# A change to a kernel

A Trainium2 kernel in raw Bass. Each change is traced through the code before it is run; then its result is given, and at the end why.

## The inputs

From the reference program:

~~~python
D_MODEL = 1024
BATCH = 1
SEQ = 256
DEPTH = 4
N_MIXERS = 3
N_A = (DEPTH + 2) // 3
N_B = (DEPTH + 1) // 3
N_C = DEPTH // 3
ATTN_GROUPS = ((128, 1), (512, 4), (2048, 16))
N_GROUPS = len(ATTN_GROUPS)
HEADS_PER_GROUP = 16
HEAD_DIM = 64
ROT_DIM = HEAD_DIM // 4
ROPE_THETA = 500000.0
QKV_WIDTH = 3 * N_GROUPS * HEADS_PER_GROUP * HEAD_DIM
ATTN_OUT_WIDTH = HEADS_PER_GROUP * HEAD_DIM
SC_WIDTH = 3
CONF_CONV_WIDTH = 31
FFN_DIM = 2816
FFN_CONV_WIDTH = 3
EPS_RMS = 1e-6
EPS_LN = 1e-5
NEG_INF = -1e30
DEPTH_2 = 1
N_META = 16
A_HEADS = 4
A_DK = 64
A_DV = 2 * A_DK
B_HEADS = 4
B_DQ = 128
B_DC = 256
B_DV = 128
IDX_HEADS = 8
IDX_DIM = 64
IDX_TOPK_MAX = 256
REL_BUCKETS = 32
REL_MAX_DIST = 128
N_BIAS_HEADS = A_HEADS + B_HEADS
D_FF = 2816
Q_BLOCK = 128
EPS = 1e-6
A_SCALE = A_DK ** -0.5
B_SCALE = B_DC ** -0.5
N_IN = sum(IN_SIZES)
IN_SPLITS = [int(v) for v in np.cumsum(IN_SIZES)[:-1]]
D_MIX = A_HEADS * A_DV + B_HEADS * B_DV
_drawn_inputs = setup_inputs
def setup_inputs(seed=0):
    out = dict(first_inputs(seed))
    for name, value in second_inputs(seed + 1).items():
        if name != "x":
            out[name + "_2"] = value
    return out
def setup_inputs(seed=0):
    import zlib
    import numpy as np
    out = dict(_drawn_inputs(seed))
    spreads = {}
    factors = {'cc_b_pw1': 7.819,
     'cc_b_dw': 3.794,
     'cc_ln_b': 7.971,
     'cc_b_pw2': 4.695,
     'rel_bias_2': 5.611,
     'ffn1_norm_2': 8.0,
     'mix_norm_2': 7.46,
     'a_q_norm_2': 8.0,
     'a_k_norm_2': 8.0,
     'a_lambda_q2_2': 26.448,
     'a_lambda_k2_2': 22.84,
     'a_subln_2': 200.0,
     'b_kv_norm_2': 8.0,
     'b_q_norm_2': 8.0,
     'ffn2_norm_2': 23.109,
     'a_lambda_q1_2': 8.0,
     'a_lambda_k1_2': 8.0}
    for name, (base, spread) in spreads.items():
        noise = np.random.default_rng([zlib.crc32(name.encode()), seed]).standard_normal(out[name].shape)
        drawn = base * np.exp(spread * noise) if base else spread * noise
        out[name] = __import__('jax').numpy.asarray(drawn.astype(out[name].dtype))
    for name, factor in factors.items():
        out[name] = (out[name] * factor).astype(out[name].dtype)
    return out
~~~

## The kernel

This version passes the check below. Parts that the changes do not touch are left out, as marked.

~~~python
import math
from contextlib import ExitStack
import numpy as np
import concourse.bass as bass
from concourse import mybir
F32 = mybir.dt.float32
F32R = mybir.dt.float32r
BF16 = mybir.dt.bfloat16
I32 = mybir.dt.int32
ALU = mybir.AluOpType
ACT = mybir.ActivationFunctionType
AX = mybir.AxisListType.X
P = 128
SEQ = 256
META = 16
TW = SEQ + META
D = 1024
KD = D // P
FF = 2816
KF = FF // P
# ... lines 21 to 28 left out
HEADS = 16
HD = 64
UNIT = SEQ + 2 * HD
N_BIAS = 8
BUCKETS = 32
SKEW = 400
# ... lines 35 to 45 left out
C_MASK = C_CAUSAL + TW
C_END = C_MASK + 1024
def constants():
# ... lines 49 to 69 left out
    for par in range(2):
        at = C_MASK + par * 512
# ... lines 72 to 85 left out
    def __init__(self, kind, n, kts, src, c0=META, w=SEQ, gain=0, bias=None, scale=1.0, layer=0, no=0):
        self.kind, self.n, self.kts, self.src = kind, n, kts, src
        self.spb = len(kts)
        self.c0, self.w = c0, w
        self.gain, self.bias, self.scale, self.layer, self.no = gain, bias, scale, layer, no
        self.s0, self.off, self.base, self.before, self.prev, self.nxt = 0, 0, {}, None, None, None
# ... lines 92 to 115 left out
def build(nc, A, out):
    col, at = {}, 0
# ... lines 118 to 124 left out
    phases = []
# ... lines 126 to 142 left out
        kind = l % 3
# ... lines 144 to 188 left out
    for ph in phases:
        ph.s0 = s
        ph.off = int(ph.ko and previous is None and count["post"] > 0)
        ph.base = dict(count)
        ph.before = previous
# ... lines 194 to 208 left out
        ph.follows = None
        if ph.kind in ("add", "postnorm"):
# ... lines 211 to 215 left out
        if ph.kind in ("ffn_in", "swiglu"):
# ... lines 217 to 222 left out
        if ph.kind in ("attention", "sc_b", "cc_mid"):
            count["hid"] += KD
        if ph.kind in ("sc_b", "cc_mid"):
            count["hh"] += KD
        if ph.kind in ("ffn_in", "cc_in", "swiglu", "sc_b"):
            count["sc"] += 4 * ph.n
    norm = None
    for ph, after in zip(phases, phases[1:]):
        ph.follows, after.prior, ph.next = after.kind, ph, after
    for ph in phases:
        norm = ph if ph.kind == "prenorm" else norm
        ph.norm = norm
# ... lines 235 to 238 left out
    for prev, ph in zip(streams, streams[1:]):
        prev.nxt, ph.prev = ph, prev
    final = Phase("end", 0, [], None)
    final.base, final.before = count, previous
    n_par_loads = par_loads()
    with ExitStack() as ctx:
        def sb(name, shape, dt=F32):
            return ctx.enter_context(nc.sbuf_tensor(name, shape, dt))
        def sem(name):
            return ctx.enter_context(nc.semaphore(name))
# ... lines 249 to 251 left out
        rpre = sb("rpre", [P, TW])
# ... lines 253 to 255 left out
        base = nc.sbuf_base
        where = [base]
        def region(nbytes):
            at = where[0]
            where[0] += -(-nbytes // 32) * 32
            return at
        TILE = TW * 4
        R_A = region(2 * KD * TILE)
        R_M = region(2 * KD * TILE)
        R_H = region(2 * KF * TILE)
        R_Q = region(48 * SEQ * 4)
# ... lines 267 to 269 left out
        a_hi = put("a_hi", [P, KD, TW], R_A, F32R)
        a_lo = put("a_lo", [P, KD, TW], R_A + KD * TILE, F32R)
# ... lines 272 to 286 left out
        gained = [put(f"gained{j}", [P, 512], R_Q + at * D) for j, at in enumerate((36, 38, 28))]
# ... lines 288 to 290 left out
        m_stage = put("m_stage", [META, D], R_Q + 44 * D)
# ... lines 292 to 305 left out
        skew_stage = put("skew_stage", [N_BIAS, SKEW], R_Q + 14 * D + D // 2)
        hot = put("hot", [BUCKETS + 1, SKEW], R_Q + 8 * D + D // 2)
# ... lines 308 to 310 left out
        v_lat = [put(f"v_lat{k}", [P, 512], at) for k, at in enumerate((R_Q + 12 * TILE, R_Q + 14 * TILE, o2 + 8 * SEQ * 4))]
# ... lines 312 to 315 left out
        iw_row = put("iw_row", [P, SEQ], o2 + 8 * SEQ * 4 + 3072 + 6144 + 8192)
# ... lines 317 to 354 left out
        ps = ctx.enter_context(nc.psum_tensor("ps", [P, 8, 512], F32))
# ... lines 356 to 359 left out
        tile_done, drained_a, drained_b = sem("tile_done"), sem("drained_a"), sem("drained_b")
        x_landed, ident_landed, const_landed = sem("x_landed"), sem("ident_landed"), sem("const_landed")
        hot_landed = sem("hot_landed")
        h_first = sem("h_first")
        raw_first = sem("raw_first")
        par_landed, par_landed_pool = sem("par_landed"), sem("par_landed_pool")
# ... lines 366 to 373 stand in the diff
            sem("sq_ready"), sem("sum_done"), sem("std_ready"), sem("rpre_ready"), sem("ahi_ready"), sem("a_ready"))
        h_ready, osq_ready, obias_ready, hT_ready = sem("h_ready"), sem("osq_ready"), sem("obias_ready"), sem("hT_ready")
        scaled, rcol_done, rcol_ready = sem("scaled"), sem("rcol_done"), sem("rcol_ready")
        post_std, out_gained, turned = sem("post_std"), sem("out_gained"), sem("turned")
# ... lines 378 to 394 left out
        iw_ready, iw_turned, iw_copied = sem("iw_ready"), sem("iw_turned"), sem("iw_copied")
# ... lines 396 to 398 left out
        ik_landed, ik_cast, ik_lo, va_turned, va_copied = (
            sem("ik_landed"), sem("ik_cast"), sem("ik_lo"), sem("va_turned"), sem("va_copied"))
# ... lines 401 to 409 left out
        ql_done, ql_copied = sem("ql_done"), sem("ql_copied")
        gn_sq, gn_sum, gn_std, gn_out = sem("gn_sq"), sem("gn_sum"), sem("gn_std"), sem("gn_out")
        ix_done, ix_relu, ix_used = sem("ix_done"), sem("ix_relu"), sem("ix_used")
# ... lines 413 to 418 stand in the diff
            if ko:
                body(0, False)
            if n > lo + 1:
                with eng.Fori(lo, n - 1) as i:
                    body(i, False)
            body(n - 1, True)
        def slot_free(eng, ph, i, j):
# ... lines 426 to 428 left out
            if ph.off and isinstance(i, int) and (i, j) in ((0, 1), (1, 0)):
                eng.wait_ge(tile_done, ph.base["t"] - 2 * j)
                return
            if ph.kind == "out" and j >= 2:
                eng.wait_ge(mid_used, ph.base["mid"] + j - 1)
# ... lines 434 to 440 stand in the diff
            elif j == 0 and ph.spb == 2:
                eng.wait_ge(tile_done, i * 4 + (ph.base["t"] - 2))
            elif j == 0:
                eng.wait_ge(mid_used, i * 4 + ph.base["mid"])
            elif j == 4:
                eng.wait_ge(tile_done, i * 4 + (ph.base["t"] + 2))
            else:
                eng.wait_ge(mid_used, i * 4 + (ph.base["mid"] + {2: 1, 3: 2, 5: 3}[j]))
        def slab_after_two(ph):
            return (ph, 1, 0) if ph.n > 1 else (ph.nxt, 0, 0)
        def first_column(ph, i):
            return META if ph.kind == "z" or ph.kind == "heads" and i % 2 == 0 else 0
        def first_slab_from(ph):
            return {"attention": 1, "cc_mid": 1, "sc_b": 3, "ffn_in": 6}[ph.prior.kind]
        def row_max(dve, no, n, x):
            u0, at = 2 * HEADS * no, 2 * (n % 3) + x
# ... lines 457 to 459 left out
            dve.tensor_tensor_reduce(prob[:, at, 0:UNIT], ps[:, 4 + 2 * (n % 2) + x, 0:UNIT],
                                     maskb[:, (n % 2) * 512:(n % 2) * 512 + UNIT], -1.0, 3.0e38, ALU.add, ALU.min,
                                     nmax[:, at:at + 1]).then_inc(max_ready, 1)
        def row_exp(act, no, n, x):
            at = 2 * (n % 3) + x
            act.wait_ge(max_ready, 2 * HEADS * no + 2 * n + x + 1)
            act.activation(prob[:, at, 0:UNIT], prob[:, at, 0:UNIT], ACT.Exp, scale=-1.0, bias=nmax[:, at:at + 1],
                           accum_out=rsum[:, at:at + 1]).then_inc(exp_ready, 1)
        def normalise(dve, no, n, x):
            at, u = 2 * (n % 3) + x, 2 * HEADS * no + 2 * n + x + 1
            dve.wait_ge(exp_ready, u)
            dve.reciprocal(rinv[:, at:at + 1], rsum[:, at:at + 1]).then_inc(rinv_ready, 1)
            dve.wait_ge(rinv_ready, u)
            dve.tensor_scalar(prob[:, at, 0:UNIT], prob[:, at, 0:UNIT], rinv[:, at:at + 1], None, ALU.mult
# ... lines 474 to 484 left out
        def h_wait(eng, ph, k):
            b = ph.before
            if k % 4 < 2:
                eng.wait_ge(drained_a, b.base["da"] + 2 * (k // 4) + k % 2 + 1)
            else:
                eng.wait_ge(drained_b, b.base["db"] + 2 * (k // 4) + k % 2 + 1)
        def wide_view(t, n):
            return t[:].rearrange("p k c -> p (k c)")[:, 0:n * 512].rearrange("p (k c) -> p k c", c=512)
        def slab_view(t, ph, j, slot):
            if ph.kind in ("out", "v"):
                return wide_view(t[slot], ph.kts[j])
            if ph.kind == "ckv":
                return t[slot][:, :, 0:P]
            return t[slot][:, 0:ph.kts[j], :]
        KEYS = [META + P, TW]
        KT = [(0, META), (META, P), (META + P, P)]
# ... lines 501 to 515 left out
        ik_hi, ik_low = (put(f"ik_{part}", [P, KD, 72], R_H + (KF + KD + 9) * TILE + at * 2304, F32R)
                         for at, part in enumerate(("hi", "low")))
# ... lines 518 to 526 left out
        head_from = [META] * 4 + [0] * 4
# ... lines 528 to 545 left out
        def head_constants(dve, link):
# ... lines 547 to 549 left out
            dve.tensor_copy(spread8[:].rearrange("p t (m d) -> p (t m) d", m=2),
                            ident[0:8, 0:8].rearrange("p (n a) -> p n a", a=1).to_broadcast([8, 8, HD]))
# ... lines 552 to 556 left out
        def head_sums(pe, t):
            g, c = t // 4, head_from[t]
            pe.wait_ge(gn_sq, 3 + t)
            if t == 0:
                pe.wait_ge(drained_b, index_ready)
# ... lines 562 to 586 left out
            c = head_from[t]
            dve.wait_ge(head_spread, t + 1)
            dve.scalar_tensor_tensor(out=z[:, t, c:], in0=z[:, t, c:], scalar=head_gain[t], in1=ps[:, HEAD_BANK[t], 0:TW - c],
                                     op0=ALU.mult, op1=ALU.mult).then_inc(gn_out, 1)
# ... lines 591 to 597 stand in the diff
                pe.wait_ge(hot_landed, 16)
                pe.matmul(ps[0:N_BIAS, 2, 0:SKEW - 1], relb, hot[:, 0:SKEW - 1], start=True, stop=True).then_inc(rel_done, 1)
        def rel_copies(act, ph):
            if ph is rel_gap:
# ... lines 602 to 609 stand in the diff
            loaded[0] += 1
            act.activation(warm[:, loaded[0]:loaded[0] + 1], ident[:, 0:1], func)
        def unit(n):
            return (n % 8) // 4, n % 4
        SEL_STEPS = 2 + 2 * (TOPK // 8)
        SCORE_BANK = [4, 0, 2]
        B_heads = [ph for ph in phases if ph.kind == "heads"][0].base
        index_ready = B_heads["db"]
        def index_weights(pe):
            pe.wait_ge(iw_ready, 1)
            for q in range(2):
                mm = pe.transpose(ps[:, 7, 8 * q:8 * q + 8], iw_row[HD:HD + 8, q * P:(q + 1) * P], ident[HD:HD + 8, HD:HD + 8])
            mm.then_inc(iw_turned, 1)
        def index_scores(pe, n):
            q, head = n // 8, n % 8
            if n == 0:
                pe.wait_ge(drained_b, index_ready)
# ... lines 627 to 631 left out
            pe.matmul(ps[:, 6 + n % 2, 0:KEYS[q]], z[rows, 12 + head // 2, META + q * P:META + (q + 1) * P],
# ... lines 633 to 650 left out
        def select(dve, step):
            for q in range(2):
# ... lines 653 to 658 left out
                if step == 0:
                    dve.wait_ge(bias_landed, 32)
# ... lines 661 to 668 left out
        def latent_query(pe, n, B):
# ... lines 670 to 677 left out
            else:
                pe.wait_ge(drained_b, B["db"] + 4 + t - 2 + 1)
            pe.matmul(ps[:, 6 + n % 2, 0:SEQ], uk[:, t, (n % 2) * P:(n % 2 + 1) * P], z[:, 8 + t, META:TW],
# ... lines 681 to 703 left out
        def turn_values(pe, head, B):
# ... lines 705 to 709 left out
            else:
                pe.wait_ge(drained_b, B["db"] + 7 + head - 2)
# ... lines 712 to 722 left out
        def mix_scores(pe, n):
            q, head = unit(n)
            w, bank = KEYS[q], SCORE_BANK[n % 3]
            if n == 0:
                pe.wait_ge(bias_landed, 32)
# ... lines 728 to 775 left out
        def turned_copy(eng, n):
            q, _ = unit(n)
            eng.wait_ge(t2_done, n + 1)
            if n >= 2:
                eng.wait_ge(o2_done, n - 1)
# ... lines 781 to 883 left out
        def mix2_tensor(pe, B):
# ... lines 885 to 919 left out
            pe.wait_ge(drained_b, B["db"])
# ... lines 921 to 933 left out
        def load_params(eng, share, landed):
            row, n = 0, 0
            for name, rows in param_rows():
# ... lines 937 to 951 left out
                for dst, piece in pieces:
                    if n % 2 == share:
                        eng.dma_start(dst, piece).then_inc(landed, 16)
# ... lines 955 to 957 left out
        def _(sp):
# ... lines 959 to 974 left out
            for ph in phases:
                if not ph.n:
                    continue
                if ph.kind == "ckv":
                    sp.wait_ge(tile_done, ph.prev.base["t"])
# ... lines 980 to 984 left out
                def load(i, j):
                    src = ph.src(i, j)
                    sp.wait_ge(lo_ready, i * ph.spb + (ph.slab(j) - 1))
# ... lines 988 to 994 left out
                if ph.kind == "out":
                    if ph.bias is not None:
                        sp.wait_ge(h_ready, 4 * ph.base["post"])
                        sp.dma_start(b_row[:], ph.bias.to_broadcast([P, D])).then_inc(bias_row_landed, 16)
                    for j in range(ph.spb):
                        load(0, j)
                        if j == first_slab_from(ph):
                            sp.wait_ge(tile_done, ph.base["t"])
# ... lines 1003 to 1006 left out
                    sp.dma_start(g_row[:], ph.gain.to_broadcast([P, D])).then_inc(gain_landed, 16)
# ... lines 1008 to 1027 left out
        def _(act):
            g0 = A["mix_norm_pre"].rearrange("a d -> (a d)").rearrange("(r p) -> r p", p=P)
            act.dma_start(gain0_stage[:], g0[0:KD, :]).then_inc(ident_landed, 16)
            act.dma_start(pos_i[:], A["positions"].to_broadcast([P, SEQ])).then_inc(pos_landed, 16)
# ... lines 1032 to 1050 left out
            def split_hi(ph, i, j):
                act.wait_ge(raw_landed[ph.slot(j)], (i * (ph.spb // 2) + (ph.slab(j) // 2 + 1)) * 16)
# ... lines 1053 to 1062 left out
            def split_ahead(ph, i, is_last):
                if not is_last:
                    split_hi(ph, i + 1, 0)
                elif ph.nxt is not None:
                    split_hi(ph.nxt, 0, ph.nxt.off)
# ... lines 1068 to 1070 left out
            def ahead(ph, i, is_last):
                if not ph.first_by_k(i):
                    split_ahead(ph, i, is_last)
# ... lines 1074 to 1077 left out
            for ph in phases:
                B = ph.base
                if ph.kind == "prenorm" and ph.before is None:
# ... lines 1081 to 1085 left out
                    for k in range(KD):
                        act.wait_ge(turned, KD * B["tok"] + k + 1)
                        g = par[:, ph.gain + k:ph.gain + k + 1] if n else gain0[:, k:k + 1]
                        o, src = a_hi[:, k, 0:w], turned_h(k, w)
# ... lines 1090 to 1107 left out
                    if w == TW:
                        act.wait_ge(meta_landed, 16)
                        act.activation(square_out[0:META].rearrange("p a c -> p (a c)"), m_stage[:], ACT.Square, accum_out=hsum[0:META, 4:5]
                                       ).then_inc(hsq_ready, 1)
                        act.wait_ge(hsq_ready, 1)
                        act.activation(hstd[0:META, 2:3], hsum[0:META, 4:5], ACT.Sqrt, bias=eps_rms[0:META], scale=1.0 / D
# ... lines 1114 to 1120 left out
                    act.copy(rpre[:, 0:w], ps[:, 7, 0:w]).then_inc(row_ready, 1)
                    if not ph.dense.off:
                        first_casts()
                elif ph.kind == "prenorm":
                    n, c0, w = B["pre"], ph.c0, ph.w
                    for k in range(KD):
                        h_wait(act, ph, k)
                        g = par[:, ph.gain + k:ph.gain + k + 1]
                        act.activation(a_hi[:, k, 0:w], h[:, k, c0:c0 + w], ACT.Copy, scale=g).then_inc(ahi_ready, 1)
                        act.activation(work[:, k, 0:w], h[:, k, c0:c0 + w], ACT.Square).then_inc(sq_ready, 1)
                    split_hi(ph.dense, 0, 1)
                    split_hi(*slab_after_two(ph.dense))
                    act.wait_ge(sum_done, B["chn"] + 1)
                    act.activation(std[:, 0:w], ps[:, 7, 0:w], ACT.Sqrt, bias=eps_rms, scale=1.0 / D
                                   ).then_inc(std_ready, 1)
# ... lines 1136 to 1142 stand in the diff
                    def body(i, is_last):
                        split_second(ph, i)
                        ahead(ph, i, is_last)
                    bodies(act, ph.n, body, ko=True)
                elif ph.kind == "v":
# ... lines 1148 to 1151 left out
                    for i in range(ph.n):
# ... lines 1153 to 1158 left out
                        split_ahead(ph, i, i == ph.n - 1)
                        for t in range(2):
                            act.wait_ge(tile_done, i * 4 + (B["t"] + t + 3))
                            drained = (drained_a, drained_b)[t]
# ... lines 1163 to 1167 left out
                            for u in range(2):
                                rows = slice(u * HD, (u + 1) * HD)
                                to = rows if group == 1 else slice((1 - u) * HD, (2 - u) * HD)
                                at = i * 512 + (u + 1 - group) * D
                                mm = act.activation(v_tok[t][to, at:at + 512], ps[rows, bank, :], ACT.Copy,
# ... lines 1173 to 1191 left out
                elif ph.kind == "out":
                    q0 = 4 * B["post"]
                    def square(n):
                        act.wait_ge(tile_done, B["t"] + n + 1)
# ... lines 1196 to 1206 left out
                    for j in range(1, ph.spb):
# ... lines 1208 to 1217 left out
                    split_ahead(ph, 0, True)
# ... lines 1219 to 1252 left out
                elif ph.kind in ("swiglu", "cc_in"):
                    w = ph.w
                    def body(i, is_last):
                        split_second(ph, i)
                        for j in range(2):
                            act.wait_ge(scaled, i * 4 + (B["sc"] + j + 1))
                            act.wait_ge(drained_b, i * 2 + (B["db"] + j - 1))
# ... lines 1260 to 1273 left out
                elif ph.kind == "sc_b":
                    def body(i, is_last):
                        split_hi(ph, i, 1)
                        for j in range(4):
                            if j == 2:
                                split_ahead(ph, i, is_last)
                            sem_j = drained_a if j < 2 else drained_b
# ... lines 1281 to 1308 left out
                elif ph.kind == "ckv":
                    skew = bass.AP(scratch.tensor, P - 1, [[N_BIAS * SKEW - 1, P], [SKEW, N_BIAS], [1, TW]])
                    split_hi(ph, 0, 1)
                    act.dma_start(rel2, skew).then_inc(bias_landed, 16)
                    act.dma_start(tmp2[:, 0, :], A["const"][:, C_CAUSAL:C_CAUSAL + TW]).then_inc(bias_landed, 16)
# ... lines 1314 to 1317 left out
                elif ph.kind == "heads":
                    for m in range(4 * ph.n):
# ... lines 1320 to 1332 left out
                        if 2 <= m <= 9:
# ... lines 1334 to 1336 left out
                            else:
                                act.wait_ge(drained_b, B["db"] + 2 * (t // 4) + t % 2 + 1)
# ... lines 1339 to 1358 left out
        def _(dve):
# ... lines 1360 to 1374 left out
            dve.memset(mark[:, 1:2], 0.0).then_inc(drained_b, 2)
# ... lines 1376 to 1417 left out
            def split_lo(ph, i, j):
# ... lines 1419 to 1424 left out
                dve.wait_ge(hi_ready, i * ph.spb + (ph.slab(j) + 1))
# ... lines 1426 to 1437 left out
            def split_ahead(ph, i, is_last):
                if not is_last:
                    split_lo(ph, i + 1, 0)
                elif ph.nxt is not None and ph.nxt.off:
                    split_low_half(ph.nxt, 0)
                elif ph.nxt is not None:
                    split_lo(ph.nxt, 0, 0)
# ... lines 1445 to 1461 left out
            def scale_in_place(ph, i, j, w):
                dve.wait_ge(tile_done, i * 4 + (ph.base["t"] + j + 1))
                tile = ps[:, j, 0:w]
                dve.tensor_tensor(tile, tile, rpre[:, 0:w], ALU.mult).then_inc(scaled, 1)
            def rope(ph, i, j, part):
                n = i * 4 + (4 * ph.n * ph.no + j + 1)
                dve.wait_ge(tile_done, i * 4 + (ph.base["t"] + j + 1))
                dve.wait_ge(rope_ready, n)
                dve.tensor_tensor(rope_sin[:, j, :], ps[:, j, 0:SEQ], rope_tab[:, 2 * part + 1, :], ALU.mult).then_inc(rope_in, 1)
                dve.tensor_tensor(rope_cos[:, j, :], ps[:, j, 0:SEQ], rope_tab[:, 2 * part, :], ALU.mult
                                  ).then_inc(drained_a if j < 2 else drained_b, 1)
# ... lines 1473 to 1486 left out
            def residual_first(post):
                dve.wait_ge(out_gained, 4 * post + 2)
                for at, end in ((0, P), (P, 512)):
                    op = dve.scalar_tensor_tensor(out=h_chunk(1)[:, at:end], in0=gained[1][:, at:end], scalar=orstd[:, 1:2],
                                                  in1=h_chunk(1)[:, at:end], op0=ALU.mult, op1=ALU.add)
                    op.then_inc(h_ready if at else h_first, 1)
            for ph in phases:
                B = ph.base
                if ph.kind == "prenorm":
                    n, w = B["pre"], ph.w
                    def moments(c):
                        at = 12 * (c % 2) + 6 * (c // 2)
                        dve.bn_stats(hstat[:, at:at + 6], h_chunk(c)).then_inc(hst_ready, 1)
# ... lines 1500 to 1558 left out
                    if ph.before is None:
                        if w == TW:
                            dve.wait_ge(hstd_ready, B["tok"] + 2)
                            link(dve.reciprocal(rtok[0:META, 2:3], hstd[0:META, 2:3]))
                            op = dve.tensor_scalar(spread[0:META, 2, 0:META], ident[0:META, 0:META], rtok[0:META, 2:3], None,
# ... lines 1564 to 1566 left out
                    else:
                        split_lo(*slab_after_two(ph.dense))
                        dve.wait_ge(std_ready, B["chn"] + 1)
                        dve.reciprocal(rpre[:, 0:w], std[:, 0:w]).then_inc(rpre_ready, 1)
                        dve.wait_ge(rpre_ready, B["chn"] + 1)
                elif ph.kind == "postnorm":
# ... lines 1573 to 1581 left out
                elif ph.kind == "v":
                    if not ph.no:
                        first_small()
                    with dve.Fori(0, ph.n - 1) as i:
                        split_lo(ph, i, 1)
                        split_ahead(ph, i, False)
                    split_lo(ph, ph.n - 1, 1)
                    for n in range(2):
                        for x in range(2):
                            row_max(dve, ph.no, n, x)
                    for x in range(2):
                        normalise(dve, ph.no, 0, x)
# ... lines 1594 to 1608 stand in the diff
                        dve.wait_ge(tile_done, B["t"] + m + 1)
                        o = z[:, m, lo:TW] if m < 12 else work[:, m - 12, :]
                        dve.tensor_tensor(o, ps[:, m % 4, lo:TW], rpre[:, lo:TW], ALU.mult
                                          ).then_inc(drained_a if m % 4 < 2 else drained_b, 1)
                    for m in range(4 * ph.n):
# ... lines 1614 to 1623 left out
                        elif m % 4 == 2 and m < 14:
                            split_ahead(ph, m // 4, False)
# ... lines 1626 to 1637 left out
                        if m == 14:
                            split_ahead(ph, m // 4, True)
# ... lines 1640 to 1645 left out
                elif ph.kind == "qk":
                    dve.wait_ge(tables_ready, 1)
                    for part in range(2):
                        dve.tensor_tensor(rope_tab[:, 2 * part, :], trc[:, part, :], rpre[:, 0:SEQ], ALU.mult)
# ... lines 1650 to 1656 stand in the diff
                            if j == 2:
                                ahead(ph, i, is_last)
                            rope(ph, i, j, part)
                    body(0, False, 0)
# ... lines 1661 to 1665 left out
                elif ph.kind == "z":
                    head_constants(dve, link)
                    dve.wait_ge(ik_cast, 1)
                    dve.tensor_tensor(ik_low[:], raw_ik[:], ik_hi[:].bitcast(F32), ALU.subtract).then_inc(ik_lo, 1)
                    for j in range(4):
                        dve.wait_ge(tile_done, B["t"] + j + 1)
                        dve.tensor_tensor(z[:, 12 + j, META:TW], ps[:, j, META:TW], rpre[:, META:TW], ALU.mult
                                          ).then_inc(drained_a if j < 2 else drained_b, 1)
                elif ph.kind == "out":
                    for j in range(1, ph.spb):
# ... lines 1676 to 1682 left out
                    split_ahead(ph, 0, True)
                elif ph.kind == "add":
# ... lines 1685 to 1687 left out
                    def add(i, j):
                        dve.wait_ge(tile_done, i * 4 + (B["t"] + j + 1))
                        o = h[:, bass.ds(i * 4 + j, 1), ph.c0:ph.c0 + w].rearrange("p a t -> p (a t)")
                        dve.scalar_tensor_tensor(out=o, in0=ps[:, 4 + j, 0:w], scalar=ph.scale, in1=o, op0=ALU.mult,
                                                 op1=ALU.add).then_inc(drained_a if j < 2 else drained_b, 1)
                    def body(i, is_last):
                        split_lo(ph, i, 1)
                        if ph.spb == 6:
# ... lines 1696 to 1699 left out
                        if ph.spb == 6:
                            split_lo(ph, i, 4)
                            split_lo(ph, i, 5)
                        split_ahead(ph, i, is_last)
# ... lines 1704 to 1725 left out
                elif ph.kind == "ffn_in":
                    taps = col["ffn_w_conv"] + ph.layer * 3 * 2 * KF
                    def tap(i, j, back):
                        g = par[:, bass.ds(i * 2 + (taps + (2 - back) * 2 * KF + (j % 2) + (j // 2) * KF), 1)]
                        return dve.scalar_tensor_tensor(out=cv[:, j, back:SEQ], in0=ps[:, j, 0:SEQ - back],
                                                        scalar=g, in1=cv[:, j, back:SEQ], op0=ALU.mult, op1=ALU.add)
                    def conv(i, js):
# ... lines 1733 to 1735 left out
                        for j in js:
                            dve.wait_ge(tap_mid, i * 4 + (B["tap"] + j + 1))
                            tap(i, j, 2).then_inc(drained_a if j < 2 else drained_b, 1)
# ... lines 1739 to 1745 left out
                        scale_in_place(ph, i, 3, SEQ)
                        conv(i, (2, 3))
                    bodies(dve, ph.n, body, ko=True)
# ... lines 1749 to 1755 stand in the diff
                        split_second(ph, i)
                        scale_in_place(ph, i, 0, w)
                        scale_in_place(ph, i, 1, w)
                        ahead(ph, i, is_last)
                        for j in range(2):
                            dve.wait_ge(drained_a, i * 2 + (B["da"] + j + 1))
                            if ph.kind == "swiglu":
                                dve.tensor_tensor(sg[:, j, 0:w], sg[:, j, 0:w], rpre[:, 0:w], ALU.mult).then_inc(scaled, 1)
                            else:
                                scale_in_place(ph, i, 2 + j, w)
                        for j in range(2):
                            dve.wait_ge(tile_done, i * 4 + (B["t"] + 3 + j))
                            dve.wait_ge(scaled, i * 4 + (B["sc"] + 3 + j))
                            if ph.kind == "swiglu":
                                dve.wait_ge(hid_ready, i * 2 + (B["hid"] + j - 1))
                                dve.tensor_tensor(hs[:, j, 0:w], ps[:, 2 + j, 0:w], sg[:, j, 0:w], ALU.mult
                                                  ).then_inc(drained_b, 1)
                            else:
                                o = gpad[:, bass.ds(i * 2 + j, 1), PAD:PAD + SEQ].rearrange("p a t -> p (a t)")
                                dve.scalar_tensor_tensor(
                                    out=o, in0=ps[:, 2 + j, 0:w],
                                    scalar=par[:, bass.ds(i * 2 + (col["cc_b_pw1"] + j), 1)],
# ... lines 1778 to 1784 stand in the diff
                        for j in range(2):
                            dve.wait_ge(tile_done, i * 4 + (B["t"] + j + 1))
                            dve.tensor_tensor(ch[:, j, :], ps[:, j, 0:SEQ], rstd[:, 0:SEQ], ALU.mult
                                              ).then_inc(drained_a, 1)
                        ahead(ph, i, is_last)
                        for j in range(2):
                            dve.wait_ge(tile_done, i * 4 + (B["t"] + 3 + j))
                            dve.wait_ge(drained_a, i * 2 + (B["da"] + j + 1))
                            dve.tensor_tensor(ch[:, 2 + j, :], ps[:, 2 + j, 0:SEQ], ch[:, j, :], ALU.mult
                                              ).then_inc(drained_b, 1)
                        w0 = col["sc_w_conv"]
                        for back in range(3):
                            for j in range(2):
                                dve.wait_ge(drained_b, i * 2 + (B["db"] + j + 1))
                                g = par[:, bass.ds(i * 2 + (w0 + (2 - back) * KD + j), 1)]
                                o = y_sc[:, bass.ds(i * 2 + j, 1), back:SEQ].rearrange("p a t -> p (a t)")
# ... lines 1801 to 1809 left out
                elif ph.kind == "sc_b":
                    for i in range(ph.n):
                        split_lo(ph, i, 1)
                        for j in range(4):
                            if j == 2:
                                split_ahead(ph, i, i == ph.n - 1)
                            scale_in_place(ph, i, j, SEQ)
                            dve.wait_ge(scaled, i * 4 + (B["sc"] + j + 1))
                            dve.tensor_tensor(work[:, 4 * i + j, 0:SEQ], ps[:, j, 0:SEQ], y_sc[:, 4 * i + j, :], ALU.mult
                                              ).then_inc(drained_a if j < 2 else drained_b, 1)
                elif ph.kind == "cc_mid":
# ... lines 1821 to 1825 left out
                    with dve.Fori(0, TAPS - 1) as j:
                        for c, k in enumerate(CC_DVE):
                            dve.wait_ge(cc_tap, j * len(CC_DVE) + (c + 1))
                            dve.scalar_tensor_tensor(out=cacc[:, k, :], in0=gpad[:, k, bass.ds(j, SEQ)],
                                                     scalar=par[:, bass.ds(j * KD + (w0 + k), 1)], in1=cacc[:, k, :],
# ... lines 1831 to 1835 left out
                    def moments(t, half):
                        at = 16 + 12 * t + 6 * half
                        return dve.bn_stats(cstat[:, at:at + 6], ps[:, 2 * t + half, :])
# ... lines 1839 to 1864 left out
        def _(pool):
            load_params(pool, 1, par_landed_pool)
            for ph in phases:
                B = ph.base
                if ph.kind in ("ffn_in", "swiglu"):
                    w = ph.w
                    def body(i, is_last):
                        for j in range(2):
                            if ph.kind == "ffn_in":
                                pool.wait_ge(silu_ready, i * 2 + (B["fs"] + j + 1))
                                pool.wait_ge(drained_b, i * 2 + (B["db"] + j + 1))
# ... lines 1876 to 1878 left out
                            else:
                                pool.wait_ge(drained_b, i * 2 + (B["db"] + j + 1))
# ... lines 1881 to 1886 left out
                elif ph.kind == "cc_in":
# ... lines 1888 to 1890 left out
                    pool.wait_ge(tile_done, B["t"])
# ... lines 1892 to 1922 left out
                elif ph.kind == "mix2":
                    pool.wait_ge(drained_a, B["da"])
                    pool.wait_ge(drained_b, B["db"])
                    pool.wait_ge(bias_landed, 32)
# ... lines 1927 to 1933 left out
        def _(pe):
# ... lines 1935 to 1953 left out
            def mm3(o, wh, wl, xh, xl, start, stop):
                pe.matmul(o, wh, xh, start=start, stop=False)
                pe.matmul(o, wh, xl, start=False, stop=False)
                return pe.matmul(o, wl, xh, start=False, stop=stop)
# ... lines 1958 to 1976 left out
            def bank_free(ph, i, j):
                if j < 2:
                    pe.wait_ge(drained_a, i * 2 + (ph.base["da"] + j - 1))
                else:
                    pe.wait_ge(drained_b, i * 2 + (ph.base["db"] + j - 3))
            def slab_split(ph, i, j):
                pe.wait_ge(lo_ready, i * ph.spb + (ph.slab(j) + 1))
            def tile(ph, i, j):
# ... lines 1985 to 1993 left out
                mm.then_inc(tile_done, 1)
# ... lines 1995 to 1998 left out
            for ph in phases:
# ... lines 2000 to 2002 left out
                elif ph.ko:
# ... lines 2004 to 2009 left out
                    def turn_tokens(k, t):
                        at = w - SEQ + t * P
# ... lines 2012 to 2027 left out
                    if tok:
# ... lines 2029 to 2047 left out
                        if n and pre.prior is rel_gap:
                            pe.wait_ge(skew_ready, 1)
# ... lines 2050 to 2062 left out
                    for k in range(KD):
# ... lines 2064 to 2071 left out
                        for j in range(2):
                            c = slice(j * P, (j + 1) * P)
                            mm = pe.matmul(ps[:, j, lo:w], wh[:, k, c], a_lo[:, k, lo:w], start=False, stop=(k == KD - 1))
                            if k == KD - 1:
                                mm.then_inc(tile_done, 1)
# ... lines 2077 to 2089 left out
                    def spread_row():
# ... lines 2091 to 2094 left out
                        for t in range(2):
                            at = w - SEQ + t * P
# ... lines 2097 to 2131 left out
                elif ph.kind == "v":
# ... lines 2133 to 2135 left out
                    for i in range(ph.n):
                        for j in range(2):
# ... lines 2138 to 2145 left out
                            for t in range(2):
                                if j == 0 and i == 0:
                                    pe.wait_ge(drained_a, B["da"])
                                elif j == 0 and i == 1:
                                    pe.wait_ge(drained_b, B["db"])
                                elif j == 0:
                                    pe.wait_ge((drained_a, drained_b)[t], i - 1 + B["da" if t == 0 else "db"])
                                c = slice(t * P, (t + 1) * P)
                                for k in range(4):
                                    mm = mm3(ps[:, 2 * (i % 2) + t, :], a_hi[:, 4 * j + k, c], a_lo[:, 4 * j + k, c],
                                             wh[:, k, :], wl[:, k, :], j + k == 0, 4 * j + k == KD - 1)
                                if j == 1:
                                    mm.then_inc(tile_done, 1)
                            if j == 0:
                                mm.then_inc(tile_done, 2)
                elif ph.kind == "sc_b":
                    with pe.Fori(0, ph.n) as i:
                        for j in range(4):
                            if j % 2 == 0:
                                slab_split(ph, i, j // 2)
                            bank_free(ph, i, j)
                            c = slice((j % 2) * P, (j % 2 + 1) * P)
                            for k in range(KD):
                                mm = mm3(ps[:, j, 0:SEQ], w_hi[ph.slot(j // 2)][:, k, c], w_lo[ph.slot(j // 2)][:, k, c],
                                         a_hi[:, k, 0:SEQ], a_lo[:, k, 0:SEQ], k == 0, k == KD - 1)
                            mm.then_inc(tile_done, 1)
                elif ph.kind == "out":
                    kf = sum(ph.kts[0::2])
                    pe.wait_ge(row_ready, B["tok"])
                    for j in range(ph.spb):
# ... lines 2176 to 2181 left out
                        for t in range(2):
# ... lines 2183 to 2186 left out
                            for k in range(ph.kts[j]):
# ... lines 2188 to 2191 left out
                                mm = mm3(out_chunk(n), hid_hi[:, k0 + k, c], hid_lo[:, k0 + k, c], wh[:, k, :], wl[:, k, :],
# ... lines 2193 to 2196 left out
                            if j >= ph.spb - 2:
                                mm.then_inc(tile_done, 1)
                        if j < ph.spb - 2:
                            mm.then_inc(mid_used, 1)
                elif ph.kind == "add":
                    if ph.spb == 2:
                        pe.wait_ge(oa_lo, 5)
                    w = ph.w
                    kf = KD if ph.spb == 2 else KF
                    with pe.Fori(0, ph.n) as i:
                        for pair in range(2):
                            k0 = 0
                            for part in range(ph.spb // 2):
                                s = ph.spb // 2 * pair + part
                                slab_split(ph, i, s)
                                for t in range(2):
                                    j = 2 * pair + t
                                    if part == 0:
                                        bank_free(ph, i, j)
                                    c = slice(t * P, (t + 1) * P)
                                    for k in range(ph.kts[s]):
                                        if j == 0 and ph.spb == 6:
                                            pe.wait_ge(hid_ready, B["hid"] - kf + k0 + k + 1)
                                        if j == 0 and ph.spb == 2:
                                            pe.wait_ge(ob_lo if k >= 4 else oa_lo, k + 1 if k >= 4 else k + 5)
                                        mm = mm3(ps[:, 4 + j, 0:w], w_hi[ph.slot(s)][:, k, c], w_lo[ph.slot(s)][:, k, c],
                                                 hid_hi[:, k0 + k, 0:w], hid_lo[:, k0 + k, 0:w], k0 + k == 0,
                                                 k0 + k == kf - 1)
                                    if k0 + ph.kts[s] == kf:
                                        mm.then_inc(tile_done, 1)
                                if k0 + ph.kts[s] < kf:
# ... lines 2228 to 2240 stand in the diff
                            mm = mm3(ps[:, j, 0:TW], w_hi[ph.slot(j)][:, k, 0:P], w_lo[ph.slot(j)][:, k, 0:P],
                                     a_hi[:, k, :], a_lo[:, k, :], k == 0, k == KD - 1)
                        mm.then_inc(tile_done, 1 + j)
# ... lines 2244 to 2280 left out
                elif ph.kind == "attention":
# ... lines 2282 to 2311 left out
                    def out_first(ks):
# ... lines 2313 to 2316 left out
                        for k in ks:
                            pe.wait_ge(hid_ready, B["hid"] + k + 1)
                            mm3(out_chunk(0), hid_hi[:, k, 0:P], hid_lo[:, k, 0:P], wh[:, k, :], wl[:, k, :], k == 0, False)
                    pe.wait_ge(drained_a, B["da"] - 1)
                    pe.wait_ge(drained_b, B["db"] - 1)
                    for n in range(HEADS):
# ... lines 2323 to 2328 left out
                        if n == 1:
                            pe.wait_ge(drained_a, B["da"])
                            pe.wait_ge(drained_b, B["db"])
# ... lines 2332 to 2336 left out
                elif ph.kind == "cc_mid":
                    for t, k in enumerate(CC_PE):
                        even = 4 + 2 * (t % 2)
                        pe.wait_ge(drained_b, ph.prior.base["db"] + k + 1)
# ... lines 2341 to 2353 left out
                    pe.wait_ge(drained_b, B["db"])
# ... lines 2355 to 2407 left out
~~~

## The check

Each version is built for the chip and then run in the instruction-level simulator with its race detector on. The run must end, and the outputs must be finite and agree with the reference within bounds. A version can fail by a data race, a semaphore race, a deadlock, NaN or inf, wrong values, a read of memory that it has not written, or a refusal by the build. The simulator fills memory that was never written with NaN and refuses most reads of bytes that still belong to an earlier tile.

## Change 1, to the kernel above

~~~diff
--- before.py
+++ after.py
@@ -366,8 +366,8 @@
         pos_landed, lam_landed, rel_landed = sem("pos_landed"), sem("lam_landed"), sem("rel_landed")
         consts_cast, par_turned, par_ready = sem("consts_cast"), sem("par_turned"), sem("par_ready")
         start_set, chain, lam_exp, cc_silu = sem("start_set"), sem("chain"), sem("lam_exp"), sem("cc_silu")
-        rel_done, skew_ready, skew_stored, bias_landed = (
-            sem("rel_done"), sem("skew_ready"), sem("skew_stored"), sem("bias_landed"))
+        rel_done, skew_ready, biases_stored, skew_stored, bias_landed = (
+            sem("rel_done"), sem("skew_ready"), sem("biases_stored"), sem("skew_stored"), sem("bias_landed"))
         trig_ready, lprod_ready, lam_done = sem("trig_ready"), sem("lprod_ready"), sem("lam_done")
         arg_ready = sem("arg_ready")
         sq_ready, sum_done, std_ready, rpre_ready, ahi_ready, a_ready = (
@@ -413,6 +413,7 @@
         s2_done, s2_biased, s2_max, s2_exp, s2_prob = (
             sem("s2_done"), sem("s2_biased"), sem("s2_max"), sem("s2_exp"), sem("s2_prob"))
         t2_done, t2_copied, o2_done = sem("t2_done"), sem("t2_copied"), sem("o2_done")
+        biases = nc.dram_tensor("biases_scratch", (N_BIAS, SKEW), F32, kind="Internal").ap()
         scratch = nc.dram_tensor("skew_scratch", (P, N_BIAS, SKEW), F32, kind="Internal").ap()
         def bodies(eng, n, body, ko=False):
             lo = 1 if ko else 0
@@ -434,7 +435,9 @@
             elif j == 1:
                 eng.wait_ge(tile_done, i * 4 + ph.base["t"])
             elif j == 0 and first:
-                if ph.prev.spb == 2 or ph.prev.kind == "out":
+                if ph.prev.kind == "ckv":
+                    eng.wait_ge(tile_done, ph.base["t"] - 3)
+                elif ph.prev.spb == 2 or ph.prev.kind == "out":
                     eng.wait_ge(tile_done, ph.base["t"] - 2)
                 else:
                     eng.wait_ge(mid_used, ph.base["mid"])
@@ -591,7 +594,7 @@
         attn = [n for n, ph in enumerate(phases) if ph.kind == "attention"][0]
         rel_phase = phases[attn + 1]
         last_qk = [ph for ph in phases if ph.kind == "qk"][-1]
-        rel_gap = [ph for ph in phases[attn:] if ph.kind == "postnorm"][0]
+        rel_gap, *skew_gaps = [ph for ph in phases[attn:] if ph.kind == "postnorm"][:3]
         def rel_sums(pe, ph):
             if ph is rel_gap:
                 pe.wait_ge(rel_landed, 16)
@@ -602,8 +605,11 @@
                 act.wait_ge(rel_done, 1)
                 act.copy(skew_stage[:, 0:SKEW - 1], ps[0:N_BIAS, 2, 0:SKEW - 1]).then_inc(skew_ready, 1)
                 act.wait_ge(skew_ready, 1)
-                act.dma_start(scratch[:, :, 0:SKEW - 1].rearrange("p h i -> h p i"),
-                              skew_stage[:, 0:SKEW - 1].rearrange("h (a i) -> h a i", a=1).to_broadcast([N_BIAS, P, SKEW - 1])
+                act.dma_start(biases[:], skew_stage[:]).then_inc(biases_stored, 16)
+            if ph in skew_gaps:
+                at = 4 * skew_gaps.index(ph)
+                act.wait_ge(biases_stored, 16)
+                act.dma_start(scratch[:, at:at + 4, :], bass.AP(biases.tensor, at * SKEW, [[0, P], [SKEW, 4], [1, SKEW]])
                               ).then_inc(skew_stored, 16)
         loaded = [0]
         def load_table(act, func):
@@ -1136,7 +1142,7 @@
                     if ph.follows in TABLES:
                         load_table(act, TABLES[ph.follows])
                 elif ph.kind == "z":
-                    act.wait_ge(skew_stored, 16)
+                    act.wait_ge(skew_stored, 32)
                     act.wait_ge(ik_landed, 16)
                     act.copy(ik_hi[:], raw_ik[:]).then_inc(ik_cast, 1)
                 elif ph.kind == "qk":
@@ -1594,15 +1600,16 @@
                     split_ahead(ph, ph.n - 1, True)
                 elif ph.kind == "ckv":
                     split_lo(ph, 0, 1)
-                    dve.wait_ge(tile_done, B["t"] + 1)
-                    dve.tensor_tensor(z[0:HD, 18, :], ps[0:HD, 2, 0:TW], rpre[0:HD], ALU.mult)
-                    dve.tensor_tensor(iw_row[HD:HD + 8, :], ps[HD:HD + 8, 2, META:TW], rpre[HD:HD + 8, META:TW], ALU.mult
-                                      ).then_inc(iw_ready, 1)
-                    dve.tensor_tensor(z[HD:P, 18, :], ps[0:HD, 2, 0:TW], rpre[0:HD], ALU.mult).then_inc(drained_b, 2)
-                    split_ahead(ph, 0, True)
                     for j in range(2):
-                        dve.wait_ge(tile_done, B["t"] + 2 + 2 * j)
+                        dve.wait_ge(tile_done, B["t"] + (1, 4)[j])
                         dve.tensor_tensor(z[:, 16 + j, :], ps[:, j, 0:TW], rpre[:], ALU.mult).then_inc(drained_a, 1)
+                        if j == 0:
+                            split_ahead(ph, 0, True)
+                            dve.wait_ge(tile_done, B["t"] + 2)
+                            dve.tensor_tensor(z[0:HD, 18, :], ps[0:HD, 2, 0:TW], rpre[0:HD], ALU.mult)
+                            dve.tensor_tensor(iw_row[HD:HD + 8, :], ps[HD:HD + 8, 2, META:TW], rpre[HD:HD + 8, META:TW],
+                                              ALU.mult).then_inc(iw_ready, 1)
+                            dve.tensor_tensor(z[HD:P, 18, :], ps[0:HD, 2, 0:TW], rpre[0:HD], ALU.mult).then_inc(drained_b, 2)
                 elif ph.kind == "heads":
                     def drain(m):
                         lo = first_column(ph, m // 4)
@@ -1650,7 +1657,7 @@
                         last = dve.tensor_tensor(rope_tab[:, 2 * part + 1, :], trs[:, part, :], rpre[:, 0:SEQ], ALU.mult)
                     link(last)
                     if ph is last_qk:
-                        dve.wait_ge(skew_stored, 16)
+                        dve.wait_ge(skew_stored, 32)
                     def body(i, is_last, part):
                         split_second(ph, i)
                         for j in range(4):
@@ -1749,7 +1756,7 @@
                 elif ph.kind in ("swiglu", "cc_in"):
                     w = ph.w
                     if ph.kind == "cc_in":
-                        dve.wait_ge(skew_stored, 16)
+                        dve.wait_ge(skew_stored, 32)
                         dve.memset(gpad[:, :, 0:PAD], 0.0).then_inc(pad_set, 1)
                         dve.wait_ge(pad_set, 1)
                     def body(i, is_last):
@@ -1778,7 +1785,7 @@
                                     in1=sg[:, j, 0:w], op0=ALU.add, op1=ALU.mult).then_inc(drained_b, 1)
                     bodies(dve, ph.n, body, ko=True)
                 elif ph.kind == "sc_ch":
-                    dve.wait_ge(skew_stored, 16)
+                    dve.wait_ge(skew_stored, 32)
                     link(dve.tensor_tensor(rstd[:, 0:SEQ], rpre[:, 0:SEQ], rpre[:, 0:SEQ], ALU.mult))
                     def body(i, is_last):
                         split_second(ph, i)
@@ -2228,13 +2235,14 @@
                                     mm.then_inc(mid_used, 1)
                                 k0 += ph.kts[s]
                 elif ph.kind == "ckv":
-                    pe.wait_ge(ik_lo, 1)
-                    bank_free(ph, 0, 2)
-                    for k in range(KD):
-                        mm = mm3(ps[0:72, 2, 0:TW], ik_hi[:, k, :], ik_low[:, k, :], a_hi[:, k, :], a_lo[:, k, :], k == 0,
-                                 k == KD - 1)
-                    mm.then_inc(tile_done, 1)
                     for j in range(2):
+                        if j == 1:
+                            pe.wait_ge(ik_lo, 1)
+                            bank_free(ph, 0, 2)
+                            for k in range(KD):
+                                mm = mm3(ps[0:72, 2, 0:TW], ik_hi[:, k, :], ik_low[:, k, :], a_hi[:, k, :], a_lo[:, k, :],
+                                         k == 0, k == KD - 1)
+                            mm.then_inc(tile_done, 1)
                         slab_split(ph, 0, j)
                         bank_free(ph, 0, j)
                         for k in range(KD):
~~~

### Trace

1. Hunks in order.
- Hunk 1 adds semaphore `biases_stored`.
- Hunk 2 adds DRAM tensor `biases_scratch`, (8, 400), F32.
- Hunk 3, `slot_free`: after `ckv`, ACT's first j=0 `split_hi` waits for `tile_done` at base t - 3 instead of - 2.
- Hunk 4: `rel_gap, *skew_gaps` are the first three `postnorm` phases from the first attention on.
- Hunk 5, `rel_copies`: in `rel_gap`, `skew_stage` goes to `biases`; in each of two `skew_gaps`, four heads go to `scratch`, each adding 16 to `skew_stored`.
- Hunks 6, 8, 9 and 10: the waits of ACT `z`, DVE last `qk`, DVE `cc_in` and DVE `sc_ch` on `skew_stored` go from 16 to 32.
- Hunk 7 (DVE `ckv`) and hunk 11 (PE `ckv`): the order becomes bank 0, bank 2 (index keys), bank 1.

2. `ckv` counts. PE j=0 adds `1 + j` = 1, the index matmul adds 1, and j=1 adds 2, so `tile_done` runs B+1, B+2, B+4, total 4 as before. DVE waits (1,4)[0] = B+1 for bank 0, B+2 for bank 2, B+4 for bank 1. These match the writers. `bank_free(ph, 0, 2)` still precedes the index matmul, and `ik_lo` is awaited before its first read of `ik_hi`/`ik_low`. DVE adds the same totals: 2 to `drained_a`, 2 to `drained_b`.

3. Does the new t - 3 free a slab too early? The phase after `ckv` has base t = B+4, so t - 3 = B+1, which is reached when the last matmul of j=0 completes. The skill's TensorE page says that matmuls complete in program order, so the slab of j=0 is no longer read. DVE's `split_ahead(ph, 0, True)` also stands after the wait for B+1, so its low half is free too. The other slab keeps `tile_done, i * 4 + ph.base["t"]` = B+4. Closed.

4. Does the DVE `ckv` reorder cycle with PE? DVE needs only B+1 to reach `split_ahead`, and PE's j=1 needs `lo_ready` for slab 1, which `split_lo(ph, 0, 1)` gives before everything. `ik_lo` is given in phase `z`. No cycle.

5. Column 399. `act.copy(skew_stage[:, 0:SKEW - 1], ...)` writes columns 0..398, while `act.dma_start(biases[:], skew_stage[:])` reads 0..399. The tile starts at R_Q + 14*1024 + 512 = R_Q + 14848, so column 399 is bytes R_Q + 16444 to 16447. That lies inside the R_Q area of 48*1024 bytes. Whether an earlier tensor wrote those bytes on partitions 0..7 rests on left-out lines; attention's use of R_Q before `rel_gap` makes it plausible. This is an open suspicion.

6. Does column 399 reach a result? The `skew` read has offset 127, row step 8*400 - 1, head step 400, and 272 columns. In row p its column is 127 - p + t, at most 127 + 271 = 398. So column 399 is copied to DRAM but never used. It can fail only as a read of bytes not written through `skew_stage`.

7. DRAM operands. For at = 0 and 4, `bass.AP(biases.tensor, at * SKEW, [[0, P], [SKEW, 4], [1, SKEW]])` reads elements 0..1599 and 1600..3199 of 3200, in bounds. The destination `scratch[:, at:at + 4, :]` is [128, 4, 400], the same shape. A repeated source is allowed; the DMA page says a broadcast source may repeat. Each fan-out waits for `biases_stored` at 16, the full count of the one store, so DRAM read-after-write is ordered. The ACT `ckv` read of `scratch` comes after ACT's own `z` wait for 32. Both increments of 16 are needed for 32, so no partial mix satisfies it.

8. When does `skew_stored` reach 32? Only when ACT has issued the fan-out of both skew gaps, and both have landed. The order of phases decides whether any waiter stands before the second gap. `kind = l % 3` with DEPTH = 4 gives layers 0, 1, 2, 3 of kinds 0, 1, 2, 0. `last_qk` waited for `skew_stored` in the passing code, so a `qk` exists after the first attention; attention is therefore the repeated kind, in layers 0 and 3. Layers 1 and 2 hold the `sc` and `cc` mixers, in either order.

9. How many `postnorm` phases stand between the first attention and the next mixer? `first_slab_from` keys the phase before `out`: attention, cc_mid, sc_b, ffn_in. So each mixer and each conv FFN ends in an `out`, which the passing code treats with one post norm (`base["post"]`). From attention of layer 0: `out`, postnorm number 1 (`rel_gap`); `ffn_in`, `out`, postnorm number 2 (first skew gap); then the layer 1 mixer, `out`, postnorm number 3 (second skew gap). The appending lines are left out, but `ffn_in` is indexed by `ph.layer` with a single set of taps per layer, which gives one FFN per layer.

10. Hand run of layer 1. After postnorm number 2 ACT's DMA brings `skew_stored` to 16. DVE enters the layer 1 mixer: `sc_ch` begins with `dve.wait_ge(skew_stored, 32)`; if the mixer is `cc`, `cc_in` begins with the same wait. The other 16 comes only from `rel_copies` with postnorm number 3.

11. Can ACT reach that call without DVE? In `sc_b` ACT works behind `sem_j = drained_a if j < 2 else drained_b`, which DVE raises in `sc_b` after `sc_ch`. In `swiglu`/`cc_in` ACT waits for `scaled`, also from DVE. In `out` ACT waits for `tile_done`, and PE's `slab_split` waits for `lo_ready`, which DVE's `split_lo` gives. DVE is parked before its first `split_second` in the phase, so none of these advance. The call site of `rel_copies` is left out; however, its argument must be the third postnorm phase, so any site in ACT's per-phase sequence at or near that phase lies behind these waits.

12. Would the old value have passed here? `skew_stored` at 16 was met by the single store in `rel_gap`, in layer 0, ahead of all four waiters. The new second half is one mixer later, so the uniform 32 is wrong for the first of them. The waits in `z`, in the last `qk` and in the layer 2 mixer come after postnorm number 3 and could be met.

13. Weighing. The `ckv` reorder closes by counts, and the DRAM operands are in bounds and ordered. Column 399 stays a lesser suspicion. The layer 1 mixer's DVE wait for 32 needs an ACT DMA that stands after that mixer's own output: a cycle DVE → ACT → PE/DVE on every schedule. The forecast is a deadlock; the remaining doubt is in the left-out phase list and call site.

Verdict before the run: it deadlocks (chance of passing: 23 in 100).

### Result

The version read memory that it had not written, or went out of bounds.

~~~text
RuntimeError: Attempt to read data for sbuf tensor skew_stage_101 (id: 67) accessed memory that's potentially conflicting with
  - qk_66 (line 269, 
~~~

## Trying a fix

Step 5 found the fault: the store of `skew_stage` takes column 399, bytes that still belong to `qk_66`. Store and fan-out both must stop at `SKEW - 1`, or column 399 is read unwritten from `biases`. Steps 10 to 12 foresee a likely deadlock; `biases_stored` already frees the staging tile.

~~~diff
--- before.py
+++ after.py
@@ -606,9 +606,10 @@
                 act.copy(skew_stage[:, 0:SKEW - 1], ps[0:N_BIAS, 2, 0:SKEW - 1]).then_inc(skew_ready, 1)
                 act.wait_ge(skew_ready, 1)
-                act.dma_start(biases[:], skew_stage[:]).then_inc(biases_stored, 16)
+                act.dma_start(biases[:, 0:SKEW - 1], skew_stage[:, 0:SKEW - 1]).then_inc(biases_stored, 16)
             if ph in skew_gaps:
                 at = 4 * skew_gaps.index(ph)
                 act.wait_ge(biases_stored, 16)
-                act.dma_start(scratch[:, at:at + 4, :], bass.AP(biases.tensor, at * SKEW, [[0, P], [SKEW, 4], [1, SKEW]])
+                act.dma_start(scratch[:, at:at + 4, 0:SKEW - 1],
+                              bass.AP(biases.tensor, at * SKEW, [[0, P], [SKEW, 4], [1, SKEW - 1]])
                               ).then_inc(skew_stored, 16)
         loaded = [0]
@@ -1757,5 +1758,5 @@
                     w = ph.w
                     if ph.kind == "cc_in":
-                        dve.wait_ge(skew_stored, 32)
+                        dve.wait_ge(biases_stored, 16)
                         dve.memset(gpad[:, :, 0:PAD], 0.0).then_inc(pad_set, 1)
                         dve.wait_ge(pad_set, 1)
@@ -1786,5 +1787,5 @@
                     bodies(dve, ph.n, body, ko=True)
                 elif ph.kind == "sc_ch":
-                    dve.wait_ge(skew_stored, 32)
+                    dve.wait_ge(biases_stored, 16)
                     link(dve.tensor_tensor(rstd[:, 0:SEQ], rpre[:, 0:SEQ], rpre[:, 0:SEQ], ALU.mult))
                     def body(i, is_last):
~~~

Every column that is stored or fanned out is now one that `act.copy` wrote, and the skew read ends at column 398. The two mixers wait only for the read of `skew_stage` to end, which comes before either skew gap, so the cycle is gone; `z` still waits for 32. What remains is the `ckv` reorder, whose counts agree, and the left-out call site of `rel_copies`. A pass is likely. Chance of passing: 85 in 100.

The patched version passed the check.

The run confirms that with both slices cut and the two mixer waits changed the kernel ends with right values; the patched version was not run on a chip. The read is removed, not hidden, and nothing of the change is given up. The deadlock was never seen, so the `cc_in` and `sc_ch` hunks are not proven, and they rest on a left-out phase order.

## Why change 1 failed

The rule comes from the check: most reads of bytes that still belong to an earlier tile are refused, whether or not the value is used later. Before the change the store's slice `skew_stage[:, 0:SKEW - 1]` protected these lines, since it took just the columns that `act.copy` writes.

By the code, only the checker objects to this read: the stale word is copied and never used. No chip run shows it.

The trace in hindsight. Step 5 found the place and left it "an open suspicion", waiting for an earlier owner of the bytes. None was needed: the printed copy ends at `SKEW - 1` and the store takes `skew_stage[:]`, so column 399 fails either as unwritten or as another tensor's.

Step 6 was right that the column is unused and that only the read can fail. Step 13 still called it "a lesser suspicion" and put the deadlock first. By the trace's own steps 9 and 10 the store stands in `rel_gap`, in layer 0, ahead of the layer 1 mixer's wait, so it is met first.

Step 7 was right about the DRAM operands: in the failing version the store of `skew_stage[:]` is meant to fill all 400 columns of `biases`, so the fault is on the SBUF side of that store.

The deadlock of steps 8 to 11 was not run, as the simulator stopped earlier. It is only likely, since the phase list and the call site of `rel_copies` are left out. The patched version does not have it: `cc_in` and `sc_ch` now wait for `biases_stored` at 16, which the store in `rel_gap` gives.

To carry over. When a change widens a read of a tile, compare the columns read with the columns written under that name. Most reads of a column not written under that name fail this check even when nobody uses it later, and the failure is met where the read runs.
